# A change to a kernel

A Trainium2 kernel in Tile for eight cores. Each change is traced through the code before it is run; then its result is given, and at the end why.

## The inputs

From the reference program:

~~~python
D_MODEL = 1024
BATCH = 1
SEQ = 512
DEPTH = 2
N_MIXERS = 2
HEAD_DIM = 64
SWA_Q_HEADS = D_MODEL // HEAD_DIM
SWA_KV_HEADS = SWA_Q_HEADS // 4
SWA_GROUP = SWA_Q_HEADS // SWA_KV_HEADS
SWA_WINDOW = 128
FOX_HEADS = D_MODEL // HEAD_DIM
BLOCK = 128
ROPE_THETA = 500000.0
ROT_DIM = HEAD_DIM // 4
N_EXPERTS = 16
N_GROUPS = 4
EXPERTS_PER_GROUP = N_EXPERTS // N_GROUPS
TOP_K = 2
D_EXPERT = D_MODEL // 4
ALPHA = (2.0 * DEPTH) ** 0.25
BETA = (8.0 * DEPTH) ** -0.25
LN_EPS = 1e-5
NEG = -1e30
N_SWA_LAYERS = (DEPTH + 1) // 2
N_FOX_LAYERS = DEPTH // 2
SWA_IN = (SWA_Q_HEADS + 2 * SWA_KV_HEADS) * HEAD_DIM
FOX_IN = 3 * FOX_HEADS * HEAD_DIM + FOX_HEADS
kernel_name = "hybrid_swa_sink_fox_deepnorm_group_moe"
_drawn_inputs = setup_float32
def setup_float32(seed: int = 0) -> dict:
    key = jax.random.key(0)
    ks = jax.random.split(key, 20)
    f32 = jnp.float32
    nrm = lambda k, shape, s: jax.random.normal(k, shape, f32) * s
    qk_cols_swa = (SWA_Q_HEADS + SWA_KV_HEADS) * HEAD_DIM
    v_cols_swa = SWA_KV_HEADS * HEAD_DIM
    swa_w_in = jnp.concatenate([
        nrm(ks[1], (N_SWA_LAYERS, D_MODEL, qk_cols_swa), D_MODEL ** -0.5),
        nrm(ks[2], (N_SWA_LAYERS, D_MODEL, v_cols_swa), D_MODEL ** -0.5 * BETA)], axis=-1)
    fox_hd = FOX_HEADS * HEAD_DIM
    fox_w_in = jnp.concatenate([
        nrm(ks[5], (N_FOX_LAYERS, D_MODEL, 2 * fox_hd), D_MODEL ** -0.5),
        nrm(ks[6], (N_FOX_LAYERS, D_MODEL, fox_hd), D_MODEL ** -0.5 * BETA),
        nrm(ks[7], (N_FOX_LAYERS, D_MODEL, FOX_HEADS), 0.5 * D_MODEL ** -0.5)], axis=-1)
    return {
        "x": jax.random.normal(ks[0], (BATCH, SEQ, D_MODEL), f32),
        "ln_gain": 1.0 + nrm(ks[3], (DEPTH, 2, D_MODEL), 0.02),
        "ln_bias": nrm(ks[4], (DEPTH, 2, D_MODEL), 0.02),
        "swa_w_in": swa_w_in,
        "swa_sinks": nrm(ks[8], (N_SWA_LAYERS, SWA_Q_HEADS), 0.5),
        "swa_w_o": nrm(ks[9], (N_SWA_LAYERS, SWA_Q_HEADS * HEAD_DIM, D_MODEL), (SWA_Q_HEADS * HEAD_DIM) ** -0.5 * BETA),
        "fox_w_in": fox_w_in,
        "fox_b_f": jax.random.uniform(ks[10], (N_FOX_LAYERS, FOX_HEADS), f32, 1.0, 6.0),
        "fox_w_o": nrm(ks[11], (N_FOX_LAYERS, fox_hd, D_MODEL), fox_hd ** -0.5 * BETA),
        "w_router": nrm(ks[12], (D_MODEL, N_EXPERTS), D_MODEL ** -0.5),
        "b_router": nrm(ks[13], (N_EXPERTS,), 0.01),
        "w_gate": nrm(ks[14], (DEPTH, N_EXPERTS, D_MODEL, D_EXPERT), D_MODEL ** -0.5),
        "w_up": nrm(ks[15], (DEPTH, N_EXPERTS, D_MODEL, D_EXPERT), D_MODEL ** -0.5),
        "w_down": nrm(ks[16], (DEPTH, N_EXPERTS, D_EXPERT, D_MODEL), D_EXPERT ** -0.5 * BETA),
    }
def setup_float32(seed=0):
    import zlib
    import numpy as np
    out = dict(_drawn_inputs(seed))
    spreads = {}
    factors = {'swa_sinks': 7.719}
    for name, (base, spread) in spreads.items():
        noise = np.random.default_rng([zlib.crc32(name.encode()), seed]).standard_normal(out[name].shape)
        drawn = base * np.exp(spread * noise) if base else spread * noise
        out[name] = __import__('jax').numpy.asarray(drawn.astype(out[name].dtype))
    for name, factor in factors.items():
        out[name] = (out[name] * factor).astype(out[name].dtype)
    return out
def setup_inputs():
    return {k: jnp.asarray(v).astype(jnp.bfloat16) for k, v in setup_float32(0).items()}
~~~

## The kernel

This version passes the check below. Parts that the changes do not touch are left out, as marked.

~~~python
import contextlib
import numpy as np
import ml_dtypes
import concourse.bass as bass
from concourse import mybir
BF = mybir.dt.bfloat16
F32 = mybir.dt.float32
ALU = mybir.AluOpType
ACTF = mybir.ActivationFunctionType
AX = mybir.AxisListType
G = [list(range(8))]
ALPHA = 4.0 ** 0.25
INVA = 1.0 / ALPHA
EPS = 1e-5 / (ALPHA * ALPHA)
C = 20
C1 = 16
BIG = 128.0
NEG = -1e30
SHARD = ("core_a", "core_b", "hbm")
def input_shard_spec():
    return {
        "w_gate": (None, SHARD, None, None),
        "w_up": (None, SHARD, None, None),
        "w_down": (None, SHARD, None, None),
    }
def _consts():
    p = np.arange(128)
    c0 = dict(ident=np.eye(128))
# ... lines 29 to 34 left out
    c2 = dict(us=us, iota=np.tile(np.arange(64)[None, :] - BIG, (128, 1)))
# ... lines 36 to 40 left out
    f1 = dict(eye=np.eye(128), perm=np.eye(128)[(p + 64) % 128], uincl=-1.0 * (p[:, None] <= p[None, :]),
              ones=-np.ones((128, 128)), epsr=np.tile([[0, 0, -128.0 * EPS] * 8], (128, 1)),
              mhalf=np.full((128, 1), -0.5))
    return dict(c0=c0, c1=c1, c2=c2, f0=f0, f1=f1)
def kernel(tc, ins, outs):
    nc = tc.nc
    V, A, PE, GP, SP = nc.vector, nc.scalar, nc.tensor, nc.gpsimd, nc.sync
    out = outs[0]
    pid = SP.partition_id()
    with tc.sbuf_pool(name="sb", bufs=1) as sb, tc.sbuf_pool(name="wk", bufs=2) as wk, \
            tc.psum_pool(name="p1", bufs=8) as p1:
        def ps(shape, dt=F32):
            return p1.tile(shape, dt, name="ps", tag="ps")
        cst = {}
        def load_const(q, grp, parts):
            dt, nd = (BF, ml_dtypes.bfloat16) if grp[0] == "c" else (F32, np.float32)
            a = np.concatenate(list(parts.values()), 1).astype(nd)
            d = nc.inline_tensor(a, name=f"const_{grp}")
            t = sb.tile([128, a.shape[1]], dt, name=f"ct_{grp}")
            q.dma_start(out=t[:], in_=d[:, :])
            o = 0
            for k, v in parts.items():
                cst[k] = t[:, o:o + v.shape[1]]
                o += v.shape[1]
        K = _consts()
        xtt = sb.tile([128, 4, 1024], BF, name="xtt", tag="bx")
        w1 = sb.tile([128, 8, 256], BF, name="w1")
        w1_in = ins["swa_w_in"][0].rearrange("(k p) n -> p k n", p=128)
        load_const(A, "c0", K["c0"])
        A.dma_start(out=xtt[:, 0, :], in_=ins["x"][0, 0:128, :])
        SP.dma_start(out=w1[:, :, 0:128], in_=w1_in[:, :, bass.ds(pid * 128, 128)])
        SP.dma_start(out=w1[:, :, 128:192], in_=w1_in[:, :, bass.ds((pid // 2) * 64 + 1024, 64)])
        SP.dma_start(out=w1[:, :, 192:256], in_=w1_in[:, :, bass.ds((pid // 2) * 64 + 1280, 64)])
        sinkt = sb.tile([128, 2], BF, name="sinkt")
        for t in range(1, 4):
# ... lines 76 to 78 left out
            if t == 2:
                load_const(SP, "c1", K["c1"])
                SP.dma_start(out=sinkt[:], in_=ins["swa_sinks"][0:1, bass.ds(pid * 2, 2)].broadcast_to([128, 2]))
        xres = sb.tile([128, 512], BF, name="xres")
        for h in range(2):
            SP.dma_start(out=xres[64 * h:64 * h + 64, :],
                         in_=ins["x"][0, bass.ds(pid * 64, 64), h * 512:(h + 1) * 512])
        wo = [sb.tile([128, 8, 1024], BF, name=f"wo{l}") for l in range(2)]
        def load_wo(l, src, halves=(0, 1)):
            v = ins[src][0].rearrange("(k p) n -> p k n", p=128)
            for i in halves:
                yield SP.dma_start(out=wo[l][:, 4 * i:4 * i + 4, :], in_=v[:, 4 * i:4 * i + 4, :])
        list(load_wo(0, "swa_w_o"))
        load_const(SP, "f1", K["f1"])
        lng = sb.tile([128, 4, 512], BF, name="lng")
        lnb = sb.tile([128, 4, 512], BF, name="lnb")
        for dst, src in ((lng, ins["ln_gain"]), (lnb, ins["ln_bias"])):
            for h in range(2):
                SP.dma_start(out=dst[64 * h:64 * h + 64, :, :],
                             in_=src.rearrange("a b d -> (a b) d")[:, h * 512:(h + 1) * 512]
                             .unsqueeze(0).broadcast_to([64, 4, 512]))
        wr = sb.tile([128, 8, 16], BF, name="wr")
        SP.dma_start(out=wr[:], in_=ins["w_router"].rearrange("(k p) e -> p k e", p=128))
        brt = sb.tile([1, 16], BF, name="brt")
        SP.dma_start(out=brt[:], in_=ins["b_router"][:].unsqueeze(0))
        load_const(SP, "c2", K["c2"])
        wf = sb.tile([128, 8, 386], BF, name="wf")
        bft = sb.tile([128, 2], BF, name="bft")
        wgt = [[[sb.tile([128, 8, 256], BF, name=f"w{n}{l}{e}") for e in range(2)] for l in range(2)] for n in "gu"]
        wdt = [[sb.tile([128, 2, 1024], BF, name=f"wd{l}{e}") for e in range(2)] for l in range(2)]
        def after(dep, *dmas):
            for d in dmas:
                tc.add_manual_dep(d.ins, dep.ins.name,
                                  mybir.DependencyInfo(mybir.DependencyClass.Sync, mybir.DependencyReason.DATA),
                                  reason="keep the DMA queues free for the exchange before")
        def load_expert(l, kind, e):
            if kind == "d":
                return SP.dma_start(out=wdt[l][e][:], in_=ins["w_down"][l, e].rearrange("(k p) f -> p k f", p=128))
            i = "gu".index(kind)
            return SP.dma_start(out=wgt[i][l][e][:],
                                in_=ins[("w_gate", "w_up")[i]][l, e].rearrange("(k p) f -> p k f", p=128))
        wf_in = ins["fox_w_in"][0].rearrange("(k p) n -> p k n", p=128)
        def load_wf(i):
            if i == 3:
                with nc.allow_non_contiguous_dma(reason="two columns"):
                    return SP.dma_start(out=wf[:, :, 384:386], in_=wf_in[:, :, bass.ds(pid * 2 + 3072, 2)])
            return SP.dma_start(out=wf[:, :, i * 128:(i + 1) * 128],
                                in_=wf_in[:, :, bass.ds(pid * 128 + i * 1024, 128)])
        load_expert(0, "g", 0)
        load_expert(0, "u", 0)
        def load_bf():
            return SP.dma_start(out=bft[:], in_=ins["fox_b_f"][0:1, bass.ds(pid * 2, 2)].broadcast_to([128, 2]))
        ident = cst["ident"]
        onesb = sb.tile([128, 128], BF, name="onesb")
        V.memset(onesb[:], 1.0)
        wz = sb.tile([128, 512], BF, name="wz")
        V.memset(wz[:], 0.0)
        def warm(n):
            for _ in range(n):
                PE.matmul(ps([128, 512])[:], lhsT=onesb[:], rhs=wz[:], start=True, stop=True)
        maskh = sb.tile([128, 2, 3, 256], BF, name="maskh")
        msrc = cst["mask"].rearrange("p (b n) -> p b n", b=3)
        for h in range(2):
            GP.tensor_copy(out=maskh[:, h], in_=msrc)
            V.tensor_copy(out=maskh[:, h, :, 0:1], in_=sinkt[:, h:h + 1].unsqueeze(1).broadcast_to([128, 3, 1]))
        cosT = cst["cos"].rearrange("p (t d) -> p t d", t=4)
        sinT = cst["sin"].rearrange("p (t d) -> p t d", t=4)
        xT = sb.tile([128, 8, 512], BF, name="xT", tag="big8")
        qT = sb.tile([128, 512], BF, name="qT")
        kT = sb.tile([128, 512], BF, name="kT")
        vz = sb.tile([128, 4, 64], BF, name="vz")
        vz0 = sb.tile([128, 4, 64], BF, name="vz0")
        asend = [sb.tile([128, 8, 64], BF, name=f"as{l}") for l in range(2)]
        pqk, pv, qk, pr_, sc, rs_, nm_ = {}, {}, {}, {}, {}, {}, {}
        pT_, po, on = {}, {}, {}
        def swa_T(t):
            tp = ps([128, 8, 128], BF)
            for k in range(8):
                PE.transpose(tp[:, k, :], xtt[:, t, k * 128:(k + 1) * 128], ident)
            (V.tensor_copy if t % 2 == 0 else A.copy)(out=xT[:, :, t * 128:(t + 1) * 128], in_=tp[:])
        def swa_Q(t, ks=range(8)):
            b, u = divmod(t, 2)
            if u == 0 and ks[0] == 0:
                pqk[b] = ps([128, 2, 192])
                pv[b] = ps([128, 2, 64])
            for k in ks:
                PE.matmul(pqk[b][:, u, :], lhsT=xT[:, k, t * 128:(t + 1) * 128], rhs=w1[:, k, 0:192],
                          start=(k == 0), stop=(k == 7))
                PE.matmul(pv[b][:, u, :], lhsT=xT[:, k, t * 128:(t + 1) * 128], rhs=w1[:, k, 192:256],
                          start=(k == 0), stop=(k == 7))
        def swa_rope_a(b):
            hd = pqk[b][:].rearrange("p t (h d) -> p t h d", h=3)
            qk[b] = wk.tile([128, 2, 192], BF, name="qk")
            A.copy(out=qk[b][:].rearrange("p t (h d) -> p t h d", h=3)[:, :, :, 16:64], in_=hd[:, :, :, 16:64])
            A.activation(out=vz[:, 2 * b:2 * b + 2, :], in_=pv[b][:], func=ACTF.Copy, scale=INVA)
            GP.tensor_copy(out=vz0[:, 2 * b:2 * b + 2, :], in_=vz[:, 2 * b:2 * b + 2, :])
            GP.memset(vz0[0:1, 2 * b:2 * b + 2, :], 0.0)
        def swa_rope_v(b):
            hd = pqk[b][:].rearrange("p t (h d) -> p t h d", h=3)
            m1 = wk.tile([128, 2, 3, 16], F32, name="m1")
            m2 = wk.tile([128, 2, 3, 16], F32, name="m2")
            cs_ = cosT[:, 2 * b:2 * b + 2].unsqueeze(2).broadcast_to([128, 2, 3, 16])
            sn_ = sinT[:, 2 * b:2 * b + 2].unsqueeze(2).broadcast_to([128, 2, 3, 16])
            V.tensor_tensor(out=m1[:], in0=hd[:, :, :, 0:16], in1=cs_, op=ALU.mult)
            V.tensor_tensor(out=m2[:, :, :, 0:8], in0=hd[:, :, :, 8:16], in1=sn_[:, :, :, 0:8], op=ALU.mult)
            V.tensor_tensor(out=m2[:, :, :, 8:16], in0=hd[:, :, :, 0:8], in1=sn_[:, :, :, 8:16], op=ALU.mult)
            V.tensor_tensor(out=qk[b][:].rearrange("p t (h d) -> p t h d", h=3)[:, :, :, 0:16], in0=m1[:], in1=m2[:],
                            op=ALU.add)
        def swa_tq(b):
            tqq = ps([128, 2, 128], BF)
            tkk = ps([128, 2, 128], BF)
            for u in range(2):
                PE.transpose(tqq[:, u, :], qk[b][:, u, 0:128], ident)
            for u in range(2):
                for h in range(2):
                    PE.transpose(tkk[64 * h:64 * h + 64, u, :], qk[b][:, u, 128:192], ident)
            tok = slice(b * 256, (b + 1) * 256)
            V.tensor_scalar(out=qT[:, tok], in0=tqq[:].rearrange("p a b -> p (a b)"), scalar1=0.125, scalar2=None,
                            op0=ALU.mult)
            (A.copy if b == 0 else V.tensor_copy)(out=kT[:, tok], in_=tkk[:].rearrange("p a b -> p (a b)"))
        def swa_mask(b):
            sc[b] = [ps([128, 2, 256]) for _ in range(2)]
            for h in range(2):
                PE.matmul(sc[b][h][:], lhsT=ident, rhs=maskh[:, h, b:b + 2, :], start=True, stop=True)
        def swa_S(b):
            for u in range(2):
                n = 2 * b + u
                lo = 128 if n == 0 else 1
                for h in range(2):
                    PE.matmul(sc[b][h][:, u, lo:256], lhsT=qT[64 * h:64 * h + 64, n * 128:(n + 1) * 128],
                              rhs=kT[64 * h:64 * h + 64, n * 128 - 128 + lo:(n + 1) * 128], start=False, stop=True,
                              skip_group_check=True)
        def swa_exp(b, h):
            if h == 0:
                nm_[b] = wk.tile([128, 2, 2], F32, name="nm")
                rs_[b] = wk.tile([128, 2, 2], F32, name="rs")
                pr_[b] = wk.tile([128, 2, 2, 256], BF, name="pr")
            V.tensor_reduce(out=nm_[b][:, h, :], in_=sc[b][h][:], axis=AX.X, op=ALU.max, negate=True)
            for u in range(2):
                A.activation(out=pr_[b][:, u, h, :], in_=sc[b][h][:, u, :], func=ACTF.Exp,
                             bias=nm_[b][:, h, u:u + 1], accum_out=rs_[b][:, u, h:h + 1])
        def kts(n):
            return [1] if n == 0 else [0, 1]
        def swa_PT(b, u, eng):
            n = 2 * b + u
            tp = ps([128, 2, 2, 128], BF)
            for h in range(2):
                for kt in kts(n):
                    PE.transpose(tp[:, h, kt, :], pr_[b][:, u, h, kt * 128:(kt + 1) * 128], ident)
            pT_[n] = wk.tile([128, 2, 2, 128], BF, name=f"pT{u}")
            k0 = kts(n)[0]
            eng(out=pT_[n][:, :, k0:2, :], in_=tp[:, :, k0:2, :])
        def swa_PV(b, u):
            n = 2 * b + u
            if u == 0:
                po[b] = ps([128, 2, 2, 64])
                on[b] = wk.tile([128, 2, 2, 64], BF, name="on")
                V.reciprocal(out=rs_[b][:], in_=rs_[b][:])
            for h in range(2):
                for kt in kts(n):
                    PE.matmul(po[b][:, u, h, :], lhsT=pT_[n][:, h, kt, :], rhs=(vz if kt else vz0)[:, n - 1 + kt, :],
                              start=(kt == kts(n)[0]), stop=(kt == 1))
            V.tensor_tensor(out=on[b][:, u], in0=po[b][:, u], in1=rs_[b][:, u].unsqueeze(2).broadcast_to([128, 2, 64]),
                            op=ALU.mult)
        def swa_out(b):
            to = ps([128, 2, 128], BF)
            for u in range(2):
                PE.transpose(to[:, u, :], on[b][:, u].rearrange("p h d -> p (h d)"), ident)
            A.copy(out=asend[0][:, 4 * b:4 * b + 4, :], in_=to[:].rearrange("p u (s t) -> p (u s) t", s=2))
        def allgather(dst, src, nm):
            with tc.collective(replica_groups=G, shared_outs=[dst], sems=1) as cc:
                inc = cc.remote_dma_broadcast_einops(dst, src, remote_sem=cc.sems[0], repeat="R p f -> S p R f")
                cc.wait_inc(cc.sems[0], inc, acquire=[dst])
        def alltoall(dst, src):
            with tc.collective(replica_groups=G, shared_outs=[dst], sems=1) as cc:
                inc = cc.remote_dma_broadcast_einops(dst, src, remote_sem=cc.sems[0], rearrange="R p S f -> S p R f")
                cc.wait_inc(cc.sems[0], inc, acquire=[dst])
        hv = [slice(0, 256), slice(256, 512)]
        def residual(x):
            mix = [ps([128, 256]) for _ in range(2)]
            for c in range(2):
                PE.matmul(mix[c][:], lhsT=ident, rhs=x[:, hv[c]], start=True, stop=True, skip_group_check=True)
            return mix
        def out_proj(l, ar, mix):
            first = None
            for c in range(2):
                for k in range(8):
                    for h in range(2):
                        m = PE.matmul(mix[c][64 * h:64 * h + 64, :], lhsT=ar[:, k, :],
                                      rhs=wo[l][:, k, h * 512 + c * 256:h * 512 + c * 256 + 256],
                                      start=False, stop=(k == 7), skip_group_check=True)
                        first = first or m
            return first
        def layer_norm(mix, i):
            pt = ps([128, 24])
            PE.matmul(pt[:], lhsT=cst["ones"][0:1, :], rhs=cst["epsr"][0:1, :], start=True, stop=True,
                      skip_group_check=True)
            st = wk.tile([128, 2, 6], F32, name="st")
            for c in range(2):
                V.bn_stats(out=st[:, c, :], in_=mix[c][:])
            sf = st[:].rearrange("p c s -> p (c s)")
            PE.matmul(pt[:, 0:12], lhsT=cst["eye"], rhs=sf, start=False, stop=True, skip_group_check=True)
            PE.matmul(pt[:, 12:24], lhsT=cst["perm"], rhs=sf, start=False, stop=True, skip_group_check=True)
            warm(6)
            mv = wk.tile([128, 4], F32, name="mv")
            V.bn_aggr(out=mv[:, 0:2], in_=pt[:])
            GP.tensor_tensor(out=mv[:, 2:3], in0=mv[:, 1:2], in1=cst["mhalf"], op=ALU.pow)
            tn = wk.tile([128, 512], F32, name="tn")
            yb = ybf[:, 0:512] if i == 3 else sb.tile([128, 512], BF, name=f"yb{i}")
            for c in range(2):
                V.scalar_tensor_tensor(out=tn[:, hv[c]], in0=mix[c][:], scalar=mv[:, 0:1], in1=lng[:, i, hv[c]],
                                       op0=ALU.subtract, op1=ALU.mult)
            for c in range(2):
                V.scalar_tensor_tensor(out=yb[:, hv[c]], in0=tn[:, hv[c]], scalar=mv[:, 2:3], in1=lnb[:, i, hv[c]],
                                       op0=ALU.mult, op1=ALU.add)
            return yb
        def transposed(yb, nm):
            tp = ps([128, 4, 128], BF)
            for j in range(4):
                PE.transpose(tp[:, j, :], yb[:, j * 128:(j + 1) * 128], ident)
            yT = sb.tile([128, 4, 128], BF, name=nm)
            V.tensor_copy(out=yT[:], in_=tp[:])
            return yT
        wid = (128, 128, 64)
        def moe(l, yb, on_pos, on_mix, slow=False):
            yg = sb.tile([128, 8, 512], BF, name="yg", tag="big8")
            selr = sb.tile([128, 8, 2], BF, name=f"selr{l}")
            outs_ = [yg[:], selr[:]]
            if not slow:
                yrs = [sb.tile([wid[i], 2, 512], BF, name=f"yr_{i}") for i in range(3)]
                outs_ += [t[:] for t in yrs]
            with contextlib.ExitStack() as stack:
                cc = stack.enter_context(tc.collective(replica_groups=G, shared_outs=outs_, sems=len(outs_)))
                inc = cc.remote_dma_broadcast_einops(yg[:], yb[:], remote_sem=cc.sems[0], repeat="R p f -> S p R f")
                cc.wait_inc(cc.sems[0], inc, acquire=[yg[:]])
                yT = transposed(yb, f"mT{l}")
                lg = ps([128, 16])
                PE.matmul(lg[:], lhsT=onesb[0:1, :], rhs=brt[:], start=True, stop=True, skip_group_check=True)
                for k in range(8):
                    h, j = divmod(k, 4)
                    for u in range(2):
                        PE.matmul(lg[64 * u:64 * u + 64, :], lhsT=yT[:, j, 64 * h:64 * h + 64], rhs=wr[:, k, :],
                                  start=False, stop=(k == 7), skip_group_check=True)
                mix = residual(yb[:])
                warm(6)
                nm = wk.tile([128, 1], F32, name="rnm")
                V.tensor_reduce(out=nm[:], in_=lg[:], axis=AX.X, op=ALU.max, negate=True)
                e = wk.tile([128, 4, 4], F32, name="re")
                ef = e[:].rearrange("p g m -> p (g m)")
                A.activation(out=ef, in_=lg[:], func=ACTF.Exp, bias=nm[:])
                s6 = wk.tile([128, 4, 6], F32, name="s6")
# ... lines 330 to 332 left out
                gs = wk.tile([128, 4], F32, name="gs")
                gm = wk.tile([128, 2], F32, name="gm")
                V.tensor_reduce(out=gm[:, 0:1], in_=s6[:], axis=AX.XY, op=ALU.max)
                V.tensor_reduce(out=gs[:], in_=s6[:], axis=AX.X, op=ALU.max)
                mk = wk.tile([128, 4, 4], F32, name="mk")
# ... lines 338 to 340 left out
                t8 = wk.tile([128, 8], F32, name="t8")
                V.max(out=t8[:], in_=mkf)
                sel = wk.tile([128, 16], BF, name="sel")
                V.tensor_scalar(out=sel[:], in0=mkf, scalar1=t8[:, 1:2], scalar2=None, op0=ALU.is_ge)
                inc = cc.remote_dma_broadcast_einops(selr[:], sel[:].rearrange("p (r e) -> p r e", e=2),
                                                     remote_sem=cc.sems[1], rearrange="R p S f -> S p R f")
                cc.wait_inc(cc.sems[1], inc, acquire=[selr[:]])
                sel_sent = cc.last_trigger.ins
                pp = ps([128, 16])
                PE.matmul(pp[:], lhsT=cst["us"][0:64, :], rhs=sel[0:64, :], start=True, stop=True)
# ... lines 351 to 355 left out
                V.reciprocal(out=gm[:, 1:2], in_=gm[:, 0:1])
                V.tensor_scalar(out=gm[:, 1:2], in0=gm[:, 1:2], scalar1=0.5 * INVA, scalar2=None, op0=ALU.mult)
                gt = wk.tile([128, 16], F32, name="gt")
                V.scalar_tensor_tensor(out=gt[:], in0=ef, scalar=gm[:, 1:2], in1=sel[:], op0=ALU.mult, op1=ALU.mult)
                def round_(c0, n, first):
                    N, n2 = 8 * n, n - C1
                    tiles = range(3 if n2 else 2)
                    Pl = sb.tile([64, 16, n], BF, name="Pl")
                    V.tensor_tensor(out=Pl[:], in0=pp[0:64, :].unsqueeze(2).broadcast_to([64, 16, n]),
                                    in1=iota[0:64, c0:c0 + n].unsqueeze(1).broadcast_to([64, 16, n]), op=ALU.is_equal)
                    pg = sb.tile([64, 320], BF, name="pg")
                    P4 = Pl[:].rearrange("p (r e) c -> p e r c", e=2)
                    g4 = gt[0:64].rearrange("p (r e) -> p e r", e=2)
                    with tc.issue_after(sel_sent) if first else contextlib.nullcontext():
                        GP.tensor_tensor(out=pg[:, 0:256].rearrange("p (e r c) -> p e r c", e=2, r=8),
                                         in0=P4[:, :, :, 0:C1], in1=g4.unsqueeze(3).broadcast_to([64, 2, 8, C1]),
                                         op=ALU.mult)
                        if n2:
                            GP.tensor_tensor(out=pg[:, 256:320].rearrange("p (e r c) -> p e r c", e=2, r=8),
                                             in0=P4[:, :, :, C1:n], in1=g4.unsqueeze(3).broadcast_to([64, 2, 8, n2]),
                                             op=ALU.mult)
                    P = sb.tile([128, 8, 2, n], BF, name="P")
                    for q in range(2):
                        m = V.tensor_tensor(
                            out=P[:, 4 * q:4 * q + 4].rearrange("p r e c -> p (r e) c"),
                            in0=pr[:, 8 * q:8 * q + 8].unsqueeze(2).broadcast_to([128, 8, n]),
                            in1=iota[:, c0:c0 + n].unsqueeze(1).broadcast_to([128, 8, n]), op=ALU.is_equal)
                    on_pos(m)
                    xs = sb.tile([128, 2, 8, N], BF, name="xs", tag="bx")
                    for j in range(4):
# ... lines 386 to 390 left out
                        for h in range(2):
                            (V.tensor_copy if h == 0 else A.copy)(
                                out=xs[:, :, h * 4 + j, :].rearrange("p e (r c) -> p e r c", r=8),
                                in_=g2[h][:].rearrange("p r e c -> p e r c"))
                    acts, hgu = [], {}
                    def gate_up(e_, i):
                        dst = hgu[e_, i] = ps([128, 2, N])
                        for q, k in enumerate((0, 4, 1, 5, 2, 6, 3, 7)):
                            for ft in range(2):
                                PE.matmul(dst[:, ft, :], lhsT=wgt[i][l][e_][:, k, ft * 128:(ft + 1) * 128],
                                          rhs=xs[:, e_, k, :], start=(q == 0 and ft == 0), stop=(q == 7),
                                          skip_group_check=True)
                    def silu(e_):
                        th = wk.tile([128, 2, N], F32, name="th")
                        A.activation(out=th[:], in_=hgu[e_, 0][:], func=ACTF.Tanh, scale=0.5)
                        V.scalar_tensor_tensor(out=th[:], in0=th[:], scalar=1.0, in1=hgu[e_, 0][:], op0=ALU.add,
                                               op1=ALU.mult)
                        return th
                    def act(e_, th):
                        ac = wk.tile([128, 2, N], BF, name="ac")
                        th4 = th[:].rearrange("p f (r c) -> p f r c", r=8)
                        hu4 = hgu[e_, 1][:].rearrange("p f (r c) -> p f r c", r=8)
                        for a, b in ((0, C1), (C1, n)):
                            if a < b:
                                V.tensor_tensor(out=ac[:, :, 8 * a:8 * b].rearrange("p f (r c) -> p f r c", r=8),
                                                in0=th4[:, :, :, a:b], in1=hu4[:, :, :, a:b], op=ALU.mult)
                        acts.append(ac)
                    def down(i, cc, sem, yr):
                        w = wid[i]
                        ys = sb.tile([w, 2, 512], BF, name=f"ys_{i}")
                        nq = 2 if i < 2 else 4
                        m = 1024 // nq
                        for q in range(nq):
                            y = ps([w, m])
                            for ft in range(2):
                                if i < 2:
                                    PE.matmul(y[:], lhsT=acts[i][:, ft, 0:8 * C1],
                                              rhs=wdt[l][i][:, ft, q * m:q * m + m], start=(ft == 0), stop=(ft == 1))
                                else:
                                    for e_ in range(2):
                                        PE.matmul(y[32 * e_:32 * e_ + 32, :], lhsT=acts[e_][:, ft, 8 * C1:N],
                                                  rhs=wdt[l][e_][:, ft, q * m:q * m + m], start=(ft == 0),
                                                  stop=(ft == 1), skip_group_check=True)
                            (V.tensor_copy if q % 2 == 0 else A.copy)(
                                out=ys[:].rearrange("p a b -> p (a b)")[:, q * m:q * m + m], in_=y[:])
                        pat = "R (S c) d -> S (R c) d" if i < 2 else "R (e S c) d -> S (e R c) d"
                        sz = dict(c=C1) if i < 2 else dict(c=n2, e=2)
                        inc = cc.remote_dma_broadcast_einops(
                            yr[:].rearrange("p a b -> p (a b)"), ys[:].rearrange("p a b -> p (a b)"),
                            remote_sem=sem, rearrange=pat, sizes=sz)
                        cc.wait_inc(sem, inc, acquire=[yr[:]])
                    gate_up(0, 0)
                    th0 = silu(0)
# ... lines 444 to 446 left out
                    th1 = silu(1)
                    gate_up(1, 1)
                    act(1, th1)
                    pc = sb.tile([128, 3, 64], BF, name="pc")
                    def weights():
                        tpc = ps([128, 3, 64], BF)
                        for i in tiles:
                            PE.transpose(tpc[0:wid[i], i, :], pg[:, i * 128:i * 128 + wid[i]], ident[0:64, 0:64])
                        A.copy(out=pc[:, 0:2], in_=tpc[:, 0:2])
                        if n2:
                            A.copy(out=pc[0:64, 2], in_=tpc[0:64, 2])
                    if first:
                        ys_ = yrs
                        down(0, cc, cc.sems[2], ys_[0])
                        weights()
                        down(1, cc, cc.sems[3], ys_[1])
                        down(2, cc, cc.sems[4], ys_[2])
                        cn = ps([128, 16])
                        PE.matmul(cn[:], lhsT=onesb[0:64, :], rhs=sel[0:64, :], start=True, stop=True)
                        V.tensor_reduce(out=fl[:, l:l + 1], in_=cn[:], axis=AX.X, op=ALU.max)
                        if l == 1:
                            V.tensor_tensor(out=ybf[:, 512:513], in0=fl[:, 0:1], in1=fl[:, 1:2], op=ALU.max)
                    else:
                        ys_ = [sb.tile([128, 2, 512], BF, name=f"yr_{i}") for i in tiles]
                        weights()
                        with tc.collective(replica_groups=G, shared_outs=[t[:] for t in ys_], sems=2) as c2:
                            for i in tiles:
                                down(i, c2, c2.sems[i], ys_[i])
                    for i in tiles:
                        for c in range(2):
                            for h in range(2):
                                last = PE.matmul(mix[c][64 * h:64 * h + 64, :], lhsT=pc[0:wid[i], i, :],
                                                 rhs=ys_[i][:, h, hv[c]], start=False, stop=True,
                                                 skip_group_check=True)
                        if first and i < 2:
                            warm(2 - i)
                    on_mix(last)
                if slow:
                    stack.close()
                    for c0 in range(0, 64, C1):
                        round_(c0, C1, False)
                else:
                    round_(0, C, True)
            return mix
        negs = sb.tile([128, 128], BF, name="negs")
        GP.memset(negs[:], -1.0)
        c3 = sb.tile([128, 4, 128], BF, name="c3")
        GP.memset(c3[:], 0.0)
        nbf = sb.tile([128, 2], F32, name="nbf")
        def fox(yb, on_ag):
            xg = [sb.tile([128, 8, 2, 64], BF, name=f"xg{j}") for j in range(4)]
            with tc.collective(replica_groups=G, shared_outs=[t[:] for t in xg], sems=4) as cc:
                for a in range(2):
                    tp = ps([128, 2, 128], BF)
                    for j in range(2):
                        PE.transpose(tp[:, j, :], yb[:, (2 * a + j) * 128:(2 * a + j + 1) * 128], ident)
                    yT = sb.tile([128, 2, 128], BF, name=f"fT{a}")
                    (V.tensor_copy if a else A.copy)(out=yT[:], in_=tp[:])
                    for j in range(2):
                        dst = xg[2 * a + j][:].rearrange("p r h t -> p r (h t)")
                        inc = cc.remote_dma_broadcast_einops(dst, yT[:, j, :], remote_sem=cc.sems[2 * a + j],
                                                             repeat="R p f -> S p R f")
                        cc.wait_inc(cc.sems[2 * a + j], inc, acquire=[xg[2 * a + j][:]])
            V.tensor_scalar(out=nbf[:], in0=bft[:], scalar1=-1.0, scalar2=None, op0=ALU.mult)
            warm(5)
            pvf = [ps([128, 2, 130]) for _ in range(2)]
            pq, pk = ps([128, 512]), ps([128, 512])
            def vf_part(j):
                for h in range(2):
                    for t in range(4):
                        for u in range(2):
                            m = PE.matmul(pvf[t // 2][64 * u:64 * u + 64, t % 2, :], lhsT=xg[j][:, 2 * t + u, h, :],
                                          rhs=wf[:, h * 4 + j, 256:386], start=(j == h == 0 and t % 2 == 0),
                                          stop=(j == 3 and h == 1), skip_group_check=True)
                return m
            def qk_part(dst, c0, j):
                for h in range(2):
                    PE.matmul(dst[:].rearrange("p (r t) -> p r t", r=8), lhsT=wf[:, h * 4 + j, c0:c0 + 128],
                              rhs=xg[j][:, :, h, :], start=(j == h == 0), stop=(j == 3 and h == 1))
# ... lines 526 to 530 left out
            lf = sb.tile([128, 4, 2], F32, name="lf")
            vf = sb.tile([128, 4, 128], BF, name="vf")
# ... lines 533 to 536 left out
            lp = sb.tile([128, 3, 2], F32, name="lp")
# ... lines 538 to 540 left out
            dum = wk.tile([128, 1], F32, name="dum")
# ... lines 542 to 545 left out
            fk = sb.tile([128, 512], BF, name="fk")
            fq = sb.tile([128, 512], BF, name="fq")
# ... lines 548 to 557 left out
            cs = sb.tile([128, 4, 2], F32, name="cs")
# ... lines 559 to 567 left out
            cT = sb.tile([128, 512], BF, name="cT")
# ... lines 569 to 575 left out
            def S(t):
                n = (t + 1) * 128
                s[t] = [ps([128, n]) for _ in range(2)]
                for h in range(2):
                    PE.matmul(s[t][h][:], lhsT=fq[64 * h:64 * h + 64, t * 128:(t + 1) * 128],
                              rhs=fk[64 * h:64 * h + 64, 0:n], start=True, stop=True, skip_group_check=True)
                for h in range(2):
                    PE.matmul(s[t][h][:], lhsT=negs[64 * h:64 * h + 3, :], rhs=cT[64 * h:64 * h + 3, 0:n],
                              start=False, stop=True, skip_group_check=True)
                for h in range(2):
                    PE.matmul(s[t][h][:, n - 128:n], lhsT=ident, rhs=causal, start=False, stop=True,
                              skip_group_check=True)
            def smax(t):
                n = (t + 1) * 128
                nm[t] = sb.tile([128, 2], F32, name=f"nmf{t}")
                rs[t] = sb.tile([128, 2], F32, name=f"rsf{t}")
                pr[t] = sb.tile([128, 2, n], BF, name=f"prf{t}")
                for h in range(2):
                    V.tensor_reduce(out=nm[t][:, h:h + 1], in_=s[t][h][:], axis=AX.X, op=ALU.max, negate=True)
                    A.activation(out=pr[t][:, h, :], in_=s[t][h][:], func=ACTF.Exp, bias=nm[t][:, h:h + 1],
                                 accum_out=rs[t][:, h:h + 1])
            def PT(t, engs):
                pT[t] = sb.tile([128, 2, t + 1, 128], BF, name=f"pTf{t}")
                for h in range(2):
                    tp = ps([128, t + 1, 128], BF)
                    for kt in range(t + 1):
                        PE.transpose(tp[:, kt, :], pr[t][:, h, kt * 128:(kt + 1) * 128], ident)
                    engs[h](out=pT[t][:, h], in_=tp[:])
            def PV(t):
                o = ps([128, 2, 64])
                V.reciprocal(out=rs[t][:], in_=rs[t][:])
                for h in range(2):
                    for kt in range(t + 1):
                        PE.matmul(o[:, h, :], lhsT=pT[t][:, h, kt, :], rhs=vf[:, kt, 64 * h:64 * h + 64],
                                  start=(kt == 0), stop=(kt == t))
                fo[t] = wk.tile([128, 2, 64], BF, name="fo")
                V.tensor_tensor(out=fo[t][:], in0=o[:], in1=rs[t][:].unsqueeze(2).broadcast_to([128, 2, 64]),
                                op=ALU.mult)
            def OT(t):
                to = ps([128, 128], BF)
                PE.transpose(to[:], fo[t][:].rearrange("p h d -> p (h d)"), ident)
                A.copy(out=asend[1][:, 2 * t:2 * t + 2, :], in_=to[:].rearrange("p (s t) -> p s t", s=2))
            vc, ac = V.tensor_copy, A.copy
            S(3); S(2); smax(3); S(1); smax(2); S(0); smax(1); PT(3, (vc, vc)); smax(0); PT(2, (vc, vc)); PV(3)
            PT(1, (vc, ac)); warm(1); PV(2); PT(0, (vc, vc)); OT(3); warm(1); PV(1); OT(2); PV(0); OT(1); warm(1); OT(0)
        fl = sb.tile([128, 2], F32, name="fl")
        ybf = sb.tile([128, 514], BF, name="ybf")
        V.memset(ybf[:, 513:514], 0.0)
        def final():
            og = [sb.tile([128, 8, 256 + 2 * i], BF, name=f"og{i}") for i in range(2)]
            with tc.collective(replica_groups=G, shared_outs=[t[:] for t in og], sems=2) as cc:
                for i in range(2):
                    inc = cc.remote_dma_broadcast_einops(og[i][:], ybf[:, i * 256:256 + i * 258], remote_sem=cc.sems[i],
                                                         repeat="R p f -> S p R f")
                    cc.wait_inc(cc.sems[i], inc, acquire=[og[i][:]])
            for i in range(2):
                for h in range(2):
                    c = h * 512 + i * 256
                    (SP if h else A).dma_start(out=out[0].rearrange("(r t) d -> t r d", r=8)[:, :, c:c + 256],
                                               in_=og[i][64 * h:64 * h + 64, :, 0:256])
            return og[1][0:1, :, 256:257]
        nop = lambda m: None
        E = mybir.EngineType
        with tc.manual_schedule(engines={E.PE, E.DVE, E.Activation}):
            ar = [sb.tile([128, 8, 64], BF, name=f"ar{l}") for l in range(2)]
# ... lines 641 to 682 left out
            yb = yb0 = layer_norm(mix, 0)
            mix = moe(0, yb,
                      lambda v: after(v, load_expert(0, "d", 0), load_expert(0, "d", 1), load_wf(0), load_wf(1)),
                      lambda m: after(m, load_wf(2), load_wf(3), load_bf()))
            yb = layer_norm(mix, 1)
            fox(yb, lambda m: after(m, *load_wo(1, "fox_w_o"), *(load_expert(1, k, e) for k, e in
                                                                (("g", 0), ("u", 0), ("g", 1), ("u", 1)))))
            mix = residual(yb[:])
            warm(2)
            alltoall(ar[1][:], asend[1][:])
            m = out_proj(1, ar[1], mix)
            after(m, load_expert(1, "d", 0), load_expert(1, "d", 1))
            yb = layer_norm(mix, 2)
            mix = moe(1, yb, nop, nop)
            layer_norm(mix, 3)
        flr = final()
        flm = sb.tile([1, 1], F32, name="flm")
        fli = sb.tile([1, 1], mybir.dt.int32, name="fli")
        V.tensor_reduce(out=flm[:], in_=flr, axis=AX.XY, op=ALU.max)
        V.tensor_copy(out=fli[:], in_=flm[:])
        most = nc.values_load(fli[0:1, 0:1], min_val=0, max_val=64)
        with tc.If(most > C):
            mix = moe(0, yb0, nop, nop, slow=True)
            yb = layer_norm(mix, 1)
            fox(yb, nop)
            mix = residual(yb[:])
            alltoall(ar[1][:], asend[1][:])
            out_proj(1, ar[1], mix)
            yb = layer_norm(mix, 2)
            mix = moe(1, yb, nop, nop, slow=True)
            layer_norm(mix, 3)
            final()
~~~

## The check

Each version is built for the chip and then run in the instruction-level simulator with its race detector on. The run must end, and the outputs must be finite and agree with the reference within bounds. A version can fail by a data race, a semaphore race, a deadlock, NaN or inf, wrong values, a read of memory that it has not written, or a refusal by the build. The simulator fills memory that was never written with NaN and refuses most reads of bytes that still belong to an earlier tile. Tile gives a tile its slot at its first write; tiles of one tag take their slots in the order in which the code first writes them, while other ready work may be reordered; a deadlock over slots is found when the kernel is built. The race detector takes semaphore waits and drains, with what follows from them, as order. Queue order serves between TensorE's matmuls and transposes, except in the row-tile case below; on another engine it does not order a compute instruction's write after an earlier compute instruction's read, whatever the distance. It also counts as data races, when nothing orders them, two engines on one PSUM bank and 32-partition quadrant, reads included; two matmuls from different row tiles of one tiling mode into one bank and quadrant; and two Pool instructions in which different Q7 cores both read or both write the same 16 partitions, the cores being counted from each operand's start partition. A wait on an engine's compute instruction covers its earlier compute instructions. Most reads of SBUF or PSUM bytes last written under another tensor's name are refused, padding included.

## Change 1, to the kernel above

~~~diff
--- before.py
+++ after.py
@@ -133,8 +133,9 @@
         V.memset(onesb[:], 1.0)
         wz = sb.tile([128, 512], BF, name="wz")
         V.memset(wz[:], 0.0)
+        warming = [True]
         def warm(n):
-            for _ in range(n):
+            for _ in range(n if warming[0] else 0):
                 PE.matmul(ps([128, 512])[:], lhsT=onesb[:], rhs=wz[:], start=True, stop=True)
         maskh = sb.tile([128, 2, 3, 256], BF, name="maskh")
         msrc = cst["mask"].rearrange("p (b n) -> p b n", b=3)
@@ -284,7 +285,7 @@
             V.bn_aggr(out=mv[:, 0:2], in_=pt[:])
             GP.tensor_tensor(out=mv[:, 2:3], in0=mv[:, 1:2], in1=cst["mhalf"], op=ALU.pow)
             tn = wk.tile([128, 512], F32, name="tn")
-            yb = ybf[:, 0:512] if i == 3 else sb.tile([128, 512], BF, name=f"yb{i}")
+            yb = ybf[:, 2:514] if i == 3 else sb.tile([128, 512], BF, name=f"yb{i}")
             for c in range(2):
                 V.scalar_tensor_tensor(out=tn[:, hv[c]], in0=mix[c][:], scalar=mv[:, 0:1], in1=lng[:, i, hv[c]],
                                        op0=ALU.subtract, op1=ALU.mult)
@@ -299,7 +300,7 @@
             yT = sb.tile([128, 4, 128], BF, name=nm)
             V.tensor_copy(out=yT[:], in_=tp[:])
             return yT
-        wid = (128, 128, 64)
+        wid = (128, 128, 16 * (C - C1))
         def moe(l, yb, on_pos, on_mix, slow=False):
             yg = sb.tile([128, 8, 512], BF, name="yg", tag="big8")
             selr = sb.tile([128, 8, 2], BF, name=f"selr{l}")
@@ -359,21 +360,21 @@
                 V.scalar_tensor_tensor(out=gt[:], in0=ef, scalar=gm[:, 1:2], in1=sel[:], op0=ALU.mult, op1=ALU.mult)
                 def round_(c0, n, first):
                     N, n2 = 8 * n, n - C1
-                    tiles = range(3 if n2 else 2)
+                    tiles = range(3 if first else 4)
+                    wd = wid if first else (128,) * 4
                     Pl = sb.tile([64, 16, n], BF, name="Pl")
                     V.tensor_tensor(out=Pl[:], in0=pp[0:64, :].unsqueeze(2).broadcast_to([64, 16, n]),
                                     in1=iota[0:64, c0:c0 + n].unsqueeze(1).broadcast_to([64, 16, n]), op=ALU.is_equal)
-                    pg = sb.tile([64, 320], BF, name="pg")
+                    pg = sb.tile([64, 16 * n], BF, name="pg")
                     P4 = Pl[:].rearrange("p (r e) c -> p e r c", e=2)
                     g4 = gt[0:64].rearrange("p (r e) -> p e r", e=2)
                     with tc.issue_after(sel_sent) if first else contextlib.nullcontext():
                         GP.tensor_tensor(out=pg[:, 0:256].rearrange("p (e r c) -> p e r c", e=2, r=8),
                                          in0=P4[:, :, :, 0:C1], in1=g4.unsqueeze(3).broadcast_to([64, 2, 8, C1]),
                                          op=ALU.mult)
-                        if n2:
-                            GP.tensor_tensor(out=pg[:, 256:320].rearrange("p (e r c) -> p e r c", e=2, r=8),
-                                             in0=P4[:, :, :, C1:n], in1=g4.unsqueeze(3).broadcast_to([64, 2, 8, n2]),
-                                             op=ALU.mult)
+                        GP.tensor_tensor(out=pg[:, 256:16 * n].rearrange("p (e r c) -> p e r c", e=2, r=8),
+                                         in0=P4[:, :, :, C1:n], in1=g4.unsqueeze(3).broadcast_to([64, 2, 8, n2]),
+                                         op=ALU.mult)
                     P = sb.tile([128, 8, 2, n], BF, name="P")
                     for q in range(2):
                         m = V.tensor_tensor(
@@ -411,30 +412,31 @@
                         th4 = th[:].rearrange("p f (r c) -> p f r c", r=8)
                         hu4 = hgu[e_, 1][:].rearrange("p f (r c) -> p f r c", r=8)
                         for a, b in ((0, C1), (C1, n)):
-                            if a < b:
-                                V.tensor_tensor(out=ac[:, :, 8 * a:8 * b].rearrange("p f (r c) -> p f r c", r=8),
-                                                in0=th4[:, :, :, a:b], in1=hu4[:, :, :, a:b], op=ALU.mult)
+                            V.tensor_tensor(out=ac[:, :, 8 * a:8 * b].rearrange("p f (r c) -> p f r c", r=8),
+                                            in0=th4[:, :, :, a:b], in1=hu4[:, :, :, a:b], op=ALU.mult)
                         acts.append(ac)
                     def down(i, cc, sem, yr):
-                        w = wid[i]
+                        w = wd[i]
+                        both = w < 128
                         ys = sb.tile([w, 2, 512], BF, name=f"ys_{i}")
-                        nq = 2 if i < 2 else 4
+                        nq = 4 if both else 2
                         m = 1024 // nq
                         for q in range(nq):
                             y = ps([w, m])
                             for ft in range(2):
-                                if i < 2:
-                                    PE.matmul(y[:], lhsT=acts[i][:, ft, 0:8 * C1],
-                                              rhs=wdt[l][i][:, ft, q * m:q * m + m], start=(ft == 0), stop=(ft == 1))
+                                if not both:
+                                    PE.matmul(y[:], lhsT=acts[i % 2][:, ft, 128 * (i // 2):128 * (i // 2) + 128],
+                                              rhs=wdt[l][i % 2][:, ft, q * m:q * m + m], start=(ft == 0),
+                                              stop=(ft == 1))
                                 else:
                                     for e_ in range(2):
-                                        PE.matmul(y[32 * e_:32 * e_ + 32, :], lhsT=acts[e_][:, ft, 8 * C1:N],
+                                        PE.matmul(y[w // 2 * e_:w // 2 * e_ + w // 2, :], lhsT=acts[e_][:, ft, 8 * C1:N],
                                                   rhs=wdt[l][e_][:, ft, q * m:q * m + m], start=(ft == 0),
                                                   stop=(ft == 1), skip_group_check=True)
                             (V.tensor_copy if q % 2 == 0 else A.copy)(
                                 out=ys[:].rearrange("p a b -> p (a b)")[:, q * m:q * m + m], in_=y[:])
-                        pat = "R (S c) d -> S (R c) d" if i < 2 else "R (e S c) d -> S (e R c) d"
-                        sz = dict(c=C1) if i < 2 else dict(c=n2, e=2)
+                        pat = "R (e S c) d -> S (e R c) d" if both else "R (S c) d -> S (R c) d"
+                        sz = dict(c=n2, e=2) if both else dict(c=C1)
                         inc = cc.remote_dma_broadcast_einops(
                             yr[:].rearrange("p a b -> p (a b)"), ys[:].rearrange("p a b -> p (a b)"),
                             remote_sem=sem, rearrange=pat, sizes=sz)
@@ -447,14 +449,13 @@
                     th1 = silu(1)
                     gate_up(1, 1)
                     act(1, th1)
-                    pc = sb.tile([128, 3, 64], BF, name="pc")
+                    pc = sb.tile([128, 4, 64], BF, name="pc")
                     def weights():
-                        tpc = ps([128, 3, 64], BF)
+                        tpc = ps([128, 4, 64], BF)
                         for i in tiles:
-                            PE.transpose(tpc[0:wid[i], i, :], pg[:, i * 128:i * 128 + wid[i]], ident[0:64, 0:64])
+                            PE.transpose(tpc[0:wd[i], i, :], pg[:, i * 128:i * 128 + wd[i]], ident[0:64, 0:64])
                         A.copy(out=pc[:, 0:2], in_=tpc[:, 0:2])
-                        if n2:
-                            A.copy(out=pc[0:64, 2], in_=tpc[0:64, 2])
+                        A.copy(out=pc[0:wd[2], 2:len(tiles)], in_=tpc[0:wd[2], 2:len(tiles)])
                     if first:
                         ys_ = yrs
                         down(0, cc, cc.sems[2], ys_[0])
@@ -465,17 +466,17 @@
                         PE.matmul(cn[:], lhsT=onesb[0:64, :], rhs=sel[0:64, :], start=True, stop=True)
                         V.tensor_reduce(out=fl[:, l:l + 1], in_=cn[:], axis=AX.X, op=ALU.max)
                         if l == 1:
-                            V.tensor_tensor(out=ybf[:, 512:513], in0=fl[:, 0:1], in1=fl[:, 1:2], op=ALU.max)
+                            V.tensor_tensor(out=ybf[:, 0:1], in0=fl[:, 0:1], in1=fl[:, 1:2], op=ALU.max)
                     else:
                         ys_ = [sb.tile([128, 2, 512], BF, name=f"yr_{i}") for i in tiles]
                         weights()
-                        with tc.collective(replica_groups=G, shared_outs=[t[:] for t in ys_], sems=2) as c2:
+                        with tc.collective(replica_groups=G, shared_outs=[t[:] for t in ys_], sems=4) as c2:
                             for i in tiles:
                                 down(i, c2, c2.sems[i], ys_[i])
                     for i in tiles:
                         for c in range(2):
                             for h in range(2):
-                                last = PE.matmul(mix[c][64 * h:64 * h + 64, :], lhsT=pc[0:wid[i], i, :],
+                                last = PE.matmul(mix[c][64 * h:64 * h + 64, :], lhsT=pc[0:wd[i], i, :],
                                                  rhs=ys_[i][:, h, hv[c]], start=False, stop=True,
                                                  skip_group_check=True)
                         if first and i < 2:
@@ -483,10 +484,10 @@
                     on_mix(last)
                 if slow:
                     stack.close()
-                    for c0 in range(0, 64, C1):
-                        round_(c0, C1, False)
+                    for c0 in range(0, 64, 2 * C1):
+                        round_(c0, 2 * C1, False)
                 else:
-                    round_(0, C, True)
+                    round_(3, C, True)
             return mix
         negs = sb.tile([128, 128], BF, name="negs")
         GP.memset(negs[:], -1.0)
@@ -620,20 +621,20 @@
             PT(1, (vc, ac)); warm(1); PV(2); PT(0, (vc, vc)); OT(3); warm(1); PV(1); OT(2); PV(0); OT(1); warm(1); OT(0)
         fl = sb.tile([128, 2], F32, name="fl")
         ybf = sb.tile([128, 514], BF, name="ybf")
-        V.memset(ybf[:, 513:514], 0.0)
+        V.memset(ybf[:, 1:2], 0.0)
         def final():
-            og = [sb.tile([128, 8, 256 + 2 * i], BF, name=f"og{i}") for i in range(2)]
+            og = [sb.tile([128, 8, 258 - 2 * i], BF, name=f"og{i}") for i in range(2)]
             with tc.collective(replica_groups=G, shared_outs=[t[:] for t in og], sems=2) as cc:
                 for i in range(2):
-                    inc = cc.remote_dma_broadcast_einops(og[i][:], ybf[:, i * 256:256 + i * 258], remote_sem=cc.sems[i],
+                    inc = cc.remote_dma_broadcast_einops(og[i][:], ybf[:, i * 258:258 + i * 256], remote_sem=cc.sems[i],
                                                          repeat="R p f -> S p R f")
                     cc.wait_inc(cc.sems[i], inc, acquire=[og[i][:]])
             for i in range(2):
                 for h in range(2):
                     c = h * 512 + i * 256
                     (SP if h else A).dma_start(out=out[0].rearrange("(r t) d -> t r d", r=8)[:, :, c:c + 256],
-                                               in_=og[i][64 * h:64 * h + 64, :, 0:256])
-            return og[1][0:1, :, 256:257]
+                                               in_=og[i][64 * h:64 * h + 64, :, 2 - 2 * i:258 - 2 * i])
+            return og[0][0:1, :, 0:1]
         nop = lambda m: None
         E = mybir.EngineType
         with tc.manual_schedule(engines={E.PE, E.DVE, E.Activation}):
@@ -701,7 +702,8 @@
         V.tensor_reduce(out=flm[:], in_=flr, axis=AX.XY, op=ALU.max)
         V.tensor_copy(out=fli[:], in_=flm[:])
         most = nc.values_load(fli[0:1, 0:1], min_val=0, max_val=64)
-        with tc.If(most > C):
+        warming[0] = False
+        with tc.If(most > 0):
             mix = moe(0, yb0, nop, nop, slow=True)
             yb = layer_norm(mix, 1)
             fox(yb, nop)
~~~

### Trace

1. The diff, hunk by hunk.
 - `warming`: a Python flag that gates `warm`, cleared before the `If`.
 - `layer_norm`: for i == 3 `yb` becomes `ybf[:, 2:514]`.
 - `wid[2]` = 16 * (C - C1).
 - `round_`: `tiles`, `wd`; `pg` becomes [64, 16n]; the `if n2` guards go.
 - `act` and `down`: the second slot block becomes two full 128-row tiles in slow rounds; new tags `ys_3`, `yr_3`.
 - `weights`: `pc` and `tpc` become [128, 4, 64].
 - Flag: `ybf[:, 0:1]`; `c2` gets four semaphores.
 - Rounds: slow uses n = 32 in two trips, fast starts at slot 3.
 - `final`: `og` widths 258 and 256; the flag returns from `og[0]`.
 - The `If` becomes `most > 0`.

2. Flag and output columns. Memset writes column 1, the flag writes column 0, and `layer_norm` writes 2:514. Trip i=0 sends `ybf[:, 0:258]`, and i=1 sends 258:514. The stores read `og[0][..., 2:258]` and `og[1][..., 0:256]`, which are y columns 0:256 and 256:512. Widths match on both sides, and every sent column has a writer in the fast pass. The slow pass leaves columns 0 and 1 as they were, in the same tile. This closes on `i * 258:258 + i * 256`.

3. Does `round_(3, C, True)` spoil the answer? `iota[:, 3:23]` lies inside 64 columns, so slots 0 to 2 are dropped and the fast output is wrong but finite. Each core's 64 tokens choose experts, so the greatest count in `cn` is positive and at most 64. `most > 0` therefore holds, and the slow branch recomputes from `yb0`, whose tile `layer_norm(mix, 0)` wrote before any dropped slot. The slow branch replaces both MoE layers and the outputs. The wrong fast values do not survive.

4. Slow slots. c0 = 0 covers 0:32 and c0 = 32 covers 32:64, the end of `iota`; there is no middle trip. n=32 gives N=256 and n2=16. `act` writes columns 0:128 for slots 0..15 and 128:256 for 16..31. `down(i)` takes expert i % 2 and block i // 2: (0,0), (1,0), (0,1), (1,1). `pg` is laid out 0:256 as (e r c) and 256:512 as (e r c), so its 128-column blocks have that same order. The weights and the rows agree.

5. Fast slots. n2=4 gives `wd` = (128, 128, 64). `both` is true only for i=2, with halves w // 2 = 32 and nq = 4, the former shapes. `pg` is 320 wide, as before. `pc[0:64, 2:3]` equals the old copy. Nothing moves here.

6. PSUM. `gate_up` has [128, 2, 256] fp32 = 2048 bytes, exactly one bank. The start flag falls only on q=0, ft=0; the second half meets clear bits and overwrites, as the Trainium skill's PSUM page says of `first_mm`. `y` is [128, 512] fp32, one bank. `tpc` is 512 bytes. `g2` is in left-out lines 386 to 390 and is not guessed at. `mix` stays open over both rounds with `start=False`, so the rounds add up.

7. Semaphores. `down(i, c2, c2.sems[i], ...)` reaches index 3, and `sems=4` provides it. Each destination has its own semaphore and its own `wait_inc`. The fast collective still has five outputs and five semaphores.

8. `warm` removed in the slow branch: it takes a PSUM tile, writes it, and nobody reads it. Removal takes away no producer and frees slots. The question closes on the body of `warm`, which writes only its own `ps` tile.

9. SBUF growth per partition. `Pl`, `pg`, `P`: 640 to 1024 each, +1152. `pc`: 384 to 512, +128. `th` in `wk`, two buffers: 1280 to 2048, +1536. `ac`, two buffers: 640 to 1024, +768. New `ys_3` and `yr_3`: +4096. `xs` becomes 2*8*256*2 = 8192, exactly `xtt`'s size under `bx`, +0. The sum is +7680 bytes. Tags are sized to their largest tile, even though the larger ones occur only inside the `If`. Is there room?

10. The `sb` total before, from printed lines.
 - Weights: `wgt` 32768, `wdt` 16384, `wo` 32768, `w1` 4096, `wf` 6176, `wr` 256: 92448.
 - `bx` 8192, `big8` 8192, `lng`+`lnb` 8192, `xres` 1024: 118048.
 - `maskh` 3072, `onesb` 256, `wz` 1024, `qT`+`kT` 2048, `vz`+`vz0` 1024, `asend` 2048, `ar` 2048: 129568.
 - `yb0..2` 3072, `mT` 2048, `yr` 6144, `ys` 6144, `Pl`+`pg`+`P`+`pc` 2304: 149280.
 - `xg` 8192, `fT` 1024, `vf`+`fk`+`fq`+`cT` 4096, `prf` 5120, `pTf` 5120, `negs`+`c3` 1280: 174112.
 - `og` 8224, `ybf` 1028: 183364.
 - Constants: c0 256, c2 384 if `us` has 128 columns, f1 537*4 = 2148, the mask's 768*2 = 1536 and cosine and sine at least 256: 187944.
 f0, any further c1 entries and small tiles are extra.

11. `wk`, two buffers each: `qk` 768, `m1`+`m2` 768, `pr` 2048, `pT0`+`pT1` 2048, `on` 512, `tn` 2048, `th` 1280, `ac` 640, `fo` 256: 10368, doubled 20736. Small statistics are extra. Before the change the printed large tiles make 208680, and small tiles and padding bring it to about 211000.

12. The Trainium skill's SBUF page gives 224 KiB active less a 16 KiB descriptor scratch, about 208 KiB = 212992 bytes. The earlier kernel fits, narrowly. Afterwards even the large tiles alone make 208680 + 7680 = 216360, which is 3368 over before any small tile. Left-out lines can only add tiles. The sharing of `bx` and `big8` fits a kernel packed close to this limit. One doubt remains: whether this build really holds back all 16 KiB. With the full 229376 bytes it would fit.

13. Remaining places. `yr_2` grows from 64 to 128 partitions at the same bytes per partition, and all rows are written by the exchange. The widened `A.copy` into `pc[0:128, 2:4]` reads transposes 2 and 3, both written just above. The GpSimd multiply has SBUF operands only.

14. Weighing: data flow, PSUM and semaphores close, and the slow path would give right values. The sum in SBUF exceeds the stated room at build time, before anything runs. The forecast is that the build refuses the kernel for lack of SBUF space; the uncertainty lies in the exact size of the reserve.

Verdict before the run: the build refuses it (chance of passing: 36 in 100).

### Result

The version was refused by the build.

~~~text
ValueError: Not enough space for pool "wk" with 23.75 kb per partition, max_allocated=0 in MemoryType.SB. There was 18.125 kb per partition left
Pool allocated at kernel.py:60
~~~

## Trying a fix

Steps 9 and 12 found it: "wk", with the larger th and ac, asks 23.75 KiB; "sb", with ys_3, yr_3, Pl, pg, P and pc grown, leaves 18.125. Freeing 5.625 KiB suffices; og0 and og1 (8224 bytes) can reuse the idle bx and big8.

~~~diff
--- before.py
+++ after.py
@@ -624,5 +624,5 @@
         V.memset(ybf[:, 1:2], 0.0)
         def final():
-            og = [sb.tile([128, 8, 258 - 2 * i], BF, name=f"og{i}") for i in range(2)]
+            og = [sb.tile([128, 8, 258 - 2 * i], BF, name=f"og{i}", tag=("bx", "big8")[i]) for i in range(2)]
             with tc.collective(replica_groups=G, shared_outs=[t[:] for t in og], sems=2) as cc:
                 for i in range(2):
~~~

The 4128 and 4096 bytes fit the 8192-byte slots, so about 26.16 KiB remains for 23.75. The last xs and yg are read before final(), and the output stores and flag read precede the slow xs and yg, so first-write order is acyclic. The new risk is remote writes into reused slots, as yg already makes after xT. The slow branch, with left-out g2 lines at n = 32, may hide a second fault. Chance of passing: 82 in 100.

The patched version passed the check.

The run confirms that the pools now fit and that the slow branch gives right values in the simulator; it was not run on a chip. The patch cures the shortage without touching the rounds; the exchange in `final()` keeps its form, but its destinations now lie in reused slots. That adds waits: the exchange waits for the last reads of `xs` and `yg`, and in the `If`, `yg` and `xs` must wait for the fast pass's output stores from `og1` and `og0`. Sharing one tag alone would free only 4128 or 4096 bytes, less than the 5760 that were missing.

## Why change 1 failed

Two pools share each partition's SBUF, and Tile sizes a tag to its largest tile even where that tile occurs only inside the `If`. The rule comes from the build's message together with Tile's tag sizing. Before the change 1.875 kb was spare, and that margin alone protected these lines; growth of 7.5 kb over both pools exceeds it.

On a chip. The build refuses this version, so no program exists and nothing reaches a chip.

The trace in hindsight. The forecast was right. Steps 9 to 12 decided it, and their sums of the listed tiles recount correctly: 187944 for `sb`, 20736 for `wk`, 208680 together, and +7680 for the change.

Step 11's "about 211000" was a guess about small tiles and left-out lines. The old `wk` comes to 22016 bytes by the message, so its unlisted tiles and any padding took 1280. With the limit of about 208 KiB the old total would be about 211000, close to that guess.

The doubt in step 12, whether the full 229376 bytes might be available so that "it would fit", is settled in effect: the space did not suffice. The message does not print the total itself. Step 14's "the slow path would give right values" holds in the patched version, which passed.

To carry over. When a change enlarges tiles or adds names, on whatever branch, add the growth per tag times the pool's buffers over all pools that are open together in SBUF and compare it with the spare space. The largest tile of a tag, on whichever branch, sizes it for as long as its pool is open.
